# A change to a kernel

A Trainium2 kernel in raw Bass. Each change is traced through the code before it is run; then its result is given, and at the end why.

## The inputs

From the reference program:

~~~python
D_MODEL = 1024
BATCH = 1
SEQ = 1024
DEPTH = 2
DEC_BATCH = 8
DEC_SEQ = 8
PAST_LEN = 4096
PAGE_SIZE = 128
F32 = jnp.float32
EPS = 1e-6
N_EVEN = (DEPTH + 1) // 2
N_ODD = DEPTH // 2
GLA_HEADS = 4
GLA_DK = 64
GLA_DV = 128
GLA_RANK = 16
GLA_TAU = 16.0
GLA_CHUNK = 64
GLA_QK = GLA_HEADS * GLA_DK
GLA_VW = GLA_HEADS * GLA_DV
MLA_HEADS = 8
MLA_NOPE = 64
MLA_ROPE = 32
MLA_V = 64
MLA_QK = MLA_NOPE + MLA_ROPE
MLA_VW = MLA_HEADS * MLA_V
Q_LORA = 384
KV_LORA = 256
ROPE_THETA = 10000.0
Q_BLOCK = 128
EVEN_SPLITS = (GLA_QK, GLA_QK, GLA_VW, GLA_VW, GLA_RANK, Q_LORA, KV_LORA, MLA_ROPE, MLA_VW)
EVEN_IN = sum(EVEN_SPLITS)
EVEN_MIX = GLA_VW + MLA_VW
D_RNN = 1280
RNN_BLOCKS = 10
RNN_BW = D_RNN // RNN_BLOCKS
CONV_W = 4
LRU_C = 8.0
kernel_name = 'hybrid_gla_mla_rglru_step'
~~~

The reference program's inputs, by name, type and shape:

~~~text
x_prompt: float32 [1, 1024, 1024]
x_sample: float32 [8, 8, 1024]
state_gla: float32 [1, 8, 4, 64, 128]
cache_ckv: float32 [1, 320, 128, 256]
cache_kr: float32 [1, 320, 128, 32]
state_rglru_h: float32 [1, 8, 1280]
state_rglru_conv: float32 [1, 8, 3, 1280]
page_table: int32 [8, 32]
ln_even: float32 [1, 1024]
w_in_even: float32 [1, 1024, 2736]
gla_w_f2: float32 [1, 16, 256]
gla_b_f: float32 [1, 256]
gla_out_norm: float32 [1, 128]
mla_q_norm: float32 [1, 384]
mla_kv_norm: float32 [1, 256]
mla_w_uq: float32 [1, 384, 768]
mla_w_ukv: float32 [1, 256, 1024]
mla_qh_norm: float32 [1, 96]
mla_kh_norm: float32 [1, 96]
w_out_even: float32 [1, 1024, 1024]
ln_odd: float32 [1, 1024]
w_in_odd: float32 [1, 1024, 2560]
conv_w: float32 [1, 4, 1280]
conv_b: float32 [1, 1280]
rg_w_a: float32 [1, 10, 128, 128]
rg_b_a: float32 [1, 1280]
rg_w_x: float32 [1, 10, 128, 128]
rg_b_x: float32 [1, 1280]
rg_lambda: float32 [1, 1280]
w_out_odd: float32 [1, 1280, 1024]
~~~

## The kernel

This version passes the check below. Parts that the changes do not touch are left out, as marked.

~~~python
from contextlib import ExitStack
import itertools
import numpy as np
import concourse.bass as bass
from concourse import mybir
F32 = mybir.dt.float32
F32R = mybir.dt.float32r
I32 = mybir.dt.int32
ALU = mybir.AluOpType
ACT = mybir.ActivationFunctionType
X = mybir.AxisListType.X
EPS = 1e-6
P = 128
DM = 1024
KC = DM // P
SEQ = 1024
NB, NT = 8, 8
NS = NB * NT
TOK = SEQ + NS
PT = SEQ // P
TILES = PT + 1
HG, DK, DV, RANK = 4, 64, 128, 16
TAU = 16.0
CH = 64
NCH = SEQ // CH
HM, NOPE, ROPE, VD = 8, 64, 32, 64
QKD = NOPE + ROPE
QL, KVL = 384, 256
QW = HG * DK
# ... lines 30 to 36 left out
PAST, PAGE = 4096, 128
# ... lines 38 to 47 left out
HALVES = (slice(0, 64), slice(64, P))
def rows(t):
    return P if t < PT else NS
def cols(t):
    return slice(t * P, t * P + rows(t))
def over(ap, axis, n):
    a = ap.unsqueeze(axis)
    shape = list(a.shape)
    shape[axis] = n
    return a.broadcast_to(shape)
class Steps:
    def __init__(self, sem):
        self.sem, self.n = sem, 0
# ... lines 61 to 64 left out
class Core:
    def __init__(self, nc, ctx):
        self.nc, self.ctx, self.kept = nc, ctx, {}
# ... lines 68 to 70 left out
        self.pool_steps = Steps(self.sem("pool_steps"))
    def inverse_root(self, pool, x):
        return pool.tensor_tensor(x, x, self.mhalf[0:x.shape[0], :].broadcast_to(list(x.shape)), ALU.pow)
    def sem(self, name):
        handle = self.nc.alloc_semaphore(name=name, num=self.spare.pop(0) if self.spare else None)
        self.own.append(handle)
        return handle
# ... lines 78 to 87 left out
        runs = []
# ... lines 89 to 95 left out
    def sb(self, ctx, name, shape, dt=F32, side="left"):
        return ctx.enter_context(self.nc.sbuf_tensor(name, shape, dt, side=side))
    def ps(self, ctx, name, shape):
        return ctx.enter_context(self.nc.psum_tensor(name, shape, F32))
# ... lines 100 to 103 left out
    def table(ctx, name, shape, rows_of=False):
# ... lines 105 to 127 left out
        step = c.dve_steps
# ... lines 129 to 139 left out
def norm_transpose(c, layer, src, gain, xh, xl, load_constants=None, wait_constants=None, prepare=None):
# ... lines 141 to 143 left out
    with ExitStack() as ctx:
# ... lines 145 to 148 left out
        sq = c.sb(ctx, tag + "sq", [P, DM])
# ... lines 150 to 159 left out
        with nc.Block() as block:
# ... lines 161 to 170 left out
            def _(act):
# ... lines 172 to 176 left out
                def high(t):
                    n = first + t
                    act.wait_ge(gained, n + 1)
                    split_high(act, xh[:, :, cols(t)], whole[:, n % 2, :, 0:rows(t)]).then_inc(high_made, 1)
# ... lines 181 to 195 left out
            def _(dve):
# ... lines 197 to 203 left out
                for t in range(TILES):
# ... lines 205 to 208 left out
                    dve.tensor_tensor(whole[:, n % 2, :, 0:rows(t)], pt[(first + t) % 2][:, :, 0:rows(t)],
                                      over(gain[:, :], 2, rows(t)), ALU.mult).then_inc(gained, 1)
# ... lines 211 to 233 left out
def project_even(c, d, xh, xl, gla_in, qm, km, et):
    first_sem = len(c.own)
    nc = c.nc
    v, qk, fa = gla_in
    RAW, PARTS = 2, 10
    blocks = [(C_Q, 512), (C_V, VW), (C_GA, VW), (C_CQ, QL), (C_CK, KVROW), (C_GB, VW)]
    with ExitStack() as ctx:
# ... lines 241 to 267 left out
        before = {u: n for n, (u, _, _) in enumerate(spilled)}
# ... lines 269 to 273 left out
        chunks = [(KC * b + k, k, c0, n) for b, (c0, n) in enumerate(blocks) for k in range(KC)]
        last_of = {0: 3, **{b: TILES - 1 for b in range(1, 6)}}
        with nc.Block() as block:
# ... lines 277 to 287 left out
            def _(dve):
# ... lines 289 to 293 left out
                def differ(out, at):
                    for gg, ee, n in zip(pieces(g), pieces(out), (CH, NT)):
# ... lines 296 to 301 left out
                def floor(i):
                    dve.wait_ge(made, units.index(("f", i)) + 1)
                    dve.tensor_scalar(g[:, :], flat(i), c.b_f[:, i:i + 1], 0.0, ALU.add, ALU.min).then_inc(floored, 1)
                    dve.wait_ge(soft, i + 1)
                    step(dve, dve.tensor_tensor(e[:, :], g[:, :], e[:, :], ALU.subtract))
                    step(dve, dve.tensor_tensor_scan(g[:, :], resets[:, :], e[:, :], 0.0, ALU.mult, ALU.add))
                    dve.sem_inc(summed, 1)
# ... lines 309 to 311 left out
                    dve.tensor_tensor(qm[:, i, :], qk[:, i, :], qm[:, i, :], ALU.mult).then_inc(scaled, 1)
                    dve.wait_ge(exped, 4 * i + 2)
                    dve.tensor_tensor(km[:, i, :], qk[:, 2 + i, :], km[:, i, :], ALU.mult).then_inc(scaled, 1)
                    dve.wait_ge(exped, 4 * i + 3)
                    dve.wait_ge(scaled, 4 * i + 2)
                    dve.tensor_tensor(qk[:, i, :], qk[:, i, :], e[:, :], ALU.mult).then_inc(scaled, 1)
                    for ee, n, dst in zip(pieces(e), (CH, NT), (et[:, i, 0:NCH], et[:, i, NCH:])):
                        step(dve, dve.tensor_copy(dst.unsqueeze(2), ee[:, :, n - 1:n]))
                    dve.wait_ge(exped, 4 * i + 4)
                    dve.tensor_tensor(qk[:, 2 + i, :], qk[:, 2 + i, :], end[:, :], ALU.mult).then_inc(scaled, 1)
# ... lines 322 to 329 left out
            def _(pe):
                for u, (b, i) in enumerate(units):
# ... lines 332 to 334 left out
                    if b == "f":
                        pe.wait_ge(decay_in, 32)
                        pe.wait_ge(kept, 5)
                        for j, (t0, n) in enumerate(NSPLIT):
                            mm = pe.matmul(z[:, j, 0:n], wf2[:, i * P:(i + 1) * P], fa[:, t0:t0 + n], start=True, stop=True)
                    elif b in (0, "fa"):
                        for k in range(KC):
# ... lines 342 to 346 left out
                            for part, (w, x) in enumerate(((high, xh), (high, xl), (low, xh))):
                                for j, (t0, n) in enumerate(THIRDS):
# ... lines 349 to 352 left out
                    else:
                        n = blocks[b][1]
                        for k in range(KC):
# ... lines 356 to 358 left out
                            for part, (x, w) in enumerate(((xh, wh), (xh, wl), (xl, wh))):
                                mm = pe.matmul(z[0:rows(i), 0, 0:n], x[:, k, cols(i)], w[:, m % PARTS, 0:n],
# ... lines 361 to 364 left out
                    if b in last_of and i == last_of[b]:
                        pe.wait_ge(made, u + 1)
                        pe.sem_inc(w_used, 1)
            @block.scalar
            def _(act):
# ... lines 370 to 396 left out
                act.activation(fh[:, KC * RANK:], c.ones[:, :], ACT.Copy, scale=0.0)
# ... lines 398 to 401 left out
                for u, (b, i) in enumerate(units):
# ... lines 403 to 410 left out
                    elif b in (0, "fa"):
                        m = P if b == 0 else RANK
                        dst = qk[:, i, :] if b == 0 else fa[:, :]
                        scale = DK ** -0.5 if b == 0 and i < 2 else 1.0
                        act.activation(dst[:, 0:2 * third].rearrange("p (a n) -> p a n", a=2), z[0:m, 0:2, 0:third],
                                       ACT.Copy, scale=scale)
                        act.activation(dst[:, 2 * third:], z[0:m, 2, 0:TOK - 2 * third], ACT.Copy, scale=scale)\
                           .then_inc(kept, 1)
                    else:
# ... lines 420 to 427 left out
                        done = act.activation(dst, z[0:r, 0, 0:blocks[b][1]], ACT.Silu if b in (2, 5) else ACT.Copy)
                        done.then_inc(kept, 1)
                        if b >= 2:
                            act.wait_ge(kept, u + 1)
                            name, lo, hi = places[b]
                            act.dma_start(d[name][cols(i), lo:hi], dst).then_inc(stored[n % 2], 16)
# ... lines 434 to 441 left out
def gla(c, d, big, ga, v, qk, qm, km, et, cqk, lat):
    first_sem = len(c.own)
    nc = c.nc
    with ExitStack() as ctx:
        csq = c.sb(ctx, "csq", [P, QL])
        cm = c.sb(ctx, "gla_causal", [P, P])
        cms = c.sb(ctx, "gla_causal_s", [NS, NS])
# ... lines 449 to 479 stand in the diff
                for dst, name in ((cm, "gla_causal"), (cms, "gla_causal_s"), (rm, "gla_rows")):
                    sp.dma_start(dst[:, :], d[name]).then_inc(masks_in, 16)
                for t in range(TILES):
# ... lines 483 to 511 stand in the diff
                    mm.then_inc(k_made, 1)
                def updates(t):
                    pe.wait_ge(k_kept, t + 1)
# ... lines 515 to 521 stand in the diff
                            mm = pe.matmul(pu[n % 2][w, h // 2, :], k_tok[s, t % 2, h * DK:(h + 1) * DK],
                                           v[s, t, h * DV:(h + 1) * DV], start=True, stop=True)
# ... lines 524 to 554 stand in the diff
                    if t + 1 < PT:
# ... lines 556 to 577 stand in the diff
                                       v[0:NS, PT, h * DV:(h + 1) * DV], start=True, stop=True)
                    mm.then_inc(u_made, 1)
# ... lines 580 to 590 stand in the diff
                    pool.tensor_tensor(g4, g4, over(c.out_norm[0:rows(t), :], 1, HG), ALU.mult).then_inc(ga_scaled, 1)
                gates(0)
                gates(1)
                for t in range(TILES):
                    if t + 2 < TILES:
                        gates(t + 2)
                    r = r4[0:rows(t), t, :]
                    pool.wait_ge(o_summed, t + 1)
                    c.pool_steps(pool, pool.tensor_scalar(r, r, EPS, None, ALU.add))
                    c.inverse_root(pool, r).then_inc(o_rooted, 1)
                pool.wait_ge(latents_squared, 1)
                c.pool_steps(pool, pool.tensor_scalar(lat[:, 0:PT, 0:2], lat[:, 0:PT, 0:2], EPS, None, ALU.add))
                c.pool_steps(pool, pool.tensor_scalar(lat[0:NS, PT:, 0:2], lat[0:NS, PT:, 0:2], EPS, None, ALU.add))
                for m in (lat[:, 0:PT, 0:2], lat[0:NS, PT:, 0:2]):
                    c.pool_steps(pool, pool.tensor_tensor(m, m, over(c.mhalf[0:m.shape[0], :], 1, m.shape[1])
                                                          .broadcast_to(list(m.shape)), ALU.pow))
            @block.scalar
            def _(act):
                for t in range(TILES):
                    r = rows(t)
                    act.wait_ge(tile_in[t // 3], 96)
                    for i, (a, b) in enumerate(((0, QL), (QL, QL + KVL), (QL + KVL, QL + KVROW))):
                        n = (QL, KVL, QKD)[i]
                        c.act_steps(act, act.activation(csq[0:r, 0:b - a], cqk[0:r, t, a:b], ACT.Square,
# ... lines 615 to 638 stand in the diff
                    step(dve, dve.scalar_tensor_tensor(out=a_sb[0:r, t % 2, 0:HG:2, 0:r], in0=pa[0][0:r, :, 0:r],
                                                       scalar=3e38, in1=over(mask[0:r, :], 1, 2),
                                                       op0=ALU.min, op1=ALU.mult))
# ... lines 642 to 667 stand in the diff
                    dve.tensor_reduce(r4[0:r, t, :], sq[0:r, :].rearrange("p (h n) -> p h n", h=HG), X, ALU.add)\
                       .then_inc(o_summed, 1)
                def finish(t):
                    r = rows(t)
                    dve.wait_ge(o_rooted, t + 1)
# ... lines 673 to 683 stand in the diff
                    keep(t + 1)
                    if t >= 1:
# ... lines 686 to 692 stand in the diff
                        last.then_inc(z_made, 1)
# ... lines 694 to 700 stand in the diff
                last.then_inc(zk_made, 1)
                finish(PT - 1)
                sums(PT)
                dve.wait_ge(o_made, TILES)
                for b in range(NB):
                    state(NCH + b)
                finish(PT)
    c.retire(first_sem)
def rotate(dve, step, out, x, a, b, rot, each=False):
    n, h = x.shape[1], ROPE // 2
    def r(lo, hi):
        return rot[:, :, lo:hi] if each else over(rot[:, lo:hi], 1, n)
# ... lines 713 to 715 left out
    return dve.tensor_tensor(out, a, b, ALU.add)
def mla_heads(c, d, cqk, lat, QT, QS, KT, VB):
    first_sem = len(c.own)
    nc = c.nc
    with ExitStack() as ctx:
# ... lines 721 to 731 left out
        pt = c.ps(ctx, "mla_pt", [P, HM, P])
        pq = c.ps(ctx, "mla_pq", [P, 2, 512])
        pkv = c.ps(ctx, "mla_pkv", [P, 2, 512])
        ph = c.ps(ctx, "mla_ph", [P, HM, P])
# ... lines 736 to 741 left out
        state_out = c.shared("gla_state_out")
        h_summed, h_rooted = c.sem("h_summed"), c.sem("h_rooted")
        def kv4(n):
            return pkv[0:n, :, :].rearrange("p a (h w) -> p a h w", w=NOPE + VD)
        def four(ap):
            return ap.rearrange("p (a h) w -> p a h w", a=2)
# ... lines 748 to 754 stand in the diff
                    sp.wait_ge(cn_made, t + 1)
                    dst = d["ckv_p"][cols(t), :] if t < PT else d["ckv_s"]
                    sp.dma_start(dst, cqk[0:rows(t), t, QL:QL + KVL]).then_inc(ckv_out, 16)
                sp.wait_ge(ckv_out, 16 * TILES)
            @block.tensor
            def _(pe):
# ... lines 761 to 808 left out
                        heads(t - 1, min(t + 2, TILES))
                heads(PT, TILES)
            @block.gpsimd
            def _(pool):
                for t in range(TILES):
                    pool.wait_ge(h_summed, t + 1)
# ... lines 815 to 821 stand in the diff
                        act.wait_ge(qkv_made, t - 1)
                    act.activation(cT[:, t % 2, :, 0:rows(t)], pt[:, 0:5, 0:rows(t)], ACT.Copy).then_inc(ct_kept, 1)
                def heads(t):
                    act.wait_ge(q_turned, t + 1)
                    act.activation(QT[:, :, cols(t)] if t < PT else QS[:, :, :], ph[0:QKD, :, 0:rows(t)], ACT.Copy)\
                       .then_inc(QT_kept, 1)
                    if t < PT:
                        act.wait_ge(k_turned, t + 1)
                        act.activation(KT[:, :, cols(t)], pt[0:QKD, :, 0:rows(t)], ACT.Copy).then_inc(KT_kept, 1)
                latents(0)
                for t in range(TILES):
# ... lines 833 to 840 left out
                    act.activation(four(q[0:r, t % 2]), pq4, ACT.Copy)
                    act.activation(four(sqq[0:r, :, :]), pq4, ACT.Square, scale=QKD ** -0.5).then_inc(q_kept, 1)
                    if t + 1 < TILES:
                        latents(t + 1)
                    if t < PT:
                        act.activation(VB[0:r, t, :].rearrange("p (a h w) -> p a h w", a=2, w=VD),
                                       kv4(r)[:, :, :, NOPE:], ACT.Copy)
                    act.activation(four(sqk[0:r, :, :]), kv4(r)[:, :, :, 0:NOPE], ACT.Square, scale=QKD ** -0.5)
                    act.activation(four(k[0:r, t % 2, :, 0:NOPE]), kv4(r)[:, :, :, 0:NOPE], ACT.Copy).then_inc(kv_kept, 1)
# ... lines 850 to 853 left out
            def _(dve):
                step = c.dve_steps
                def latents(t):
                    r = rows(t)
                    dve.scalar_tensor_tensor(out=cqk[0:r, t, 0:QL], in0=cqk[0:r, t, 0:QL], scalar=lat[0:r, t, 0:1],
                                             in1=c.q_norm[0:r, :], op0=ALU.mult, op1=ALU.mult)
                    ckv = cqk[0:r, t, QL:QL + KVL]
                    dve.scalar_tensor_tensor(out=ckv, in0=ckv, scalar=lat[0:r, t, 1:2],
# ... lines 862 to 868 stand in the diff
                    step(dve, dve.tensor_tensor(g, cqk[0:r, tt, QL + KVL:], over(c.kh_norm[0:r, NOPE:], 1, n), ALU.mult))
                    step(dve, rotate(dve, step, g, g, ta[0:r, 0:n, :], tb[0:r, 0:n, :], c.rot[0:r, tt, :], True))
                for t in range(TILES):
                    r = rows(t)
                    qt, kt = q[0:r, t % 2], k[0:r, t % 2]
# ... lines 874 to 877 left out
                    step(dve, dve.tensor_reduce(rq, sqq[0:r, :, :], X, ALU.add))
                    step(dve, dve.tensor_scalar(rq, rq, EPS, None, ALU.add))
                    dve.wait_ge(kv_kept, t + 1)
                    step(dve, dve.tensor_reduce(rk, sqk[0:r, :, :], X, ALU.add))
                    dve.tensor_scalar(rk, rk, lat[0:r, t, 2:3], EPS, ALU.add, ALU.add).then_inc(h_summed, 1)
                    step(dve, dve.tensor_tensor(qt, qt, over(c.gq[0:r, :], 1, HM), ALU.mult))
                    dve.wait_ge(h_rooted, t + 1)
                    step(dve, dve.tensor_tensor(qt, qt, over(rq, 2, QKD), ALU.mult))
                    step(dve, rotate(dve, step, qt[:, :, NOPE:], qt[:, :, NOPE:], ta[0:r, :, :], tb[0:r, :, :],
                                     c.rot[0:r, t, :]))
                    if t < PT:
                        dve.tensor_tensor(kt[:, :, 0:NOPE], kt[:, :, 0:NOPE], over(rk, 2, NOPE), ALU.mult)
                        step(dve, dve.tensor_tensor(kt[:, :, NOPE:], over(krr[0:r, t, :], 1, HM), over(rk, 2, ROPE),
# ... lines 891 to 897 left out
                    dve.sem_inc(heads_made, 1)
    c.retire(first_sem)
def prompt_attention(c, d, big, QT, KT, VB, gb, wk, nmask):
# ... lines 901 to 906 left out
    last_of = {i: n for n, (i, h) in enumerate(units)}
# ... lines 908 to 920 left out
    with ExitStack() as ctx:
# ... lines 922 to 927 left out
        s = [c.ps(ctx, f"att_s{i}", [P, 2 * 512]) for i in range(2)]
        pt = [c.ps(ctx, f"att_pt{i}", [P, 4, P]) for i in range(2)]
        po = [c.ps(ctx, f"att_po{i}", [P, 512]) for i in range(2)]
# ... lines 931 to 942 left out
        with nc.Block() as block:
# ... lines 944 to 950 left out
            def _(pe):
                def score(n):
# ... lines 953 to 955 left out
                    for e in range(HEADS[i]):
                        for a in range(0, (i + 1) * P, 512):
                            w = min(512, (i + 1) * P - a)
                            mm = pe.matmul(heads(n)[:, e, a:a + w], QT[:, h + e, cols(i)], KT[:, h + e, a:a + w],
# ... lines 960 to 975 left out
                def value(n):
# ... lines 977 to 979 left out
                    for at in parts[n]:
                        pe.wait_ge(t_kept, p_before[at + 1])
                        _, lo, hi = order[at]
                        for b in range(lo, hi):
                            e, j = blocks[n][b]
                            mm = pe.matmul(po[n % 2][:, (e - h) * VD:(e - h + 1) * VD], prT[:, n % 2, b, :],
# ... lines 986 to 1006 left out
            def _(act):
                def keep_out(i):
                    act.wait_ge(o_turned, PT - i)
                    act.activation(big[:, 4:8, cols(i)], pt[outs[i] % 2][:, :, :], ACT.Copy).then_inc(o_kept, 1)
                for n, (i, h) in enumerate(units):
# ... lines 1012 to 1027 left out
            def _(dve):
                step = c.dve_steps
                dve.wait_ge(att_in, 32)
                def biggest(n):
# ... lines 1032 to 1034 left out
                    step(dve, dve.tensor_tensor(diag, diag, over(causal[:, :], 1, HEADS[i]), ALU.add))
# ... lines 1036 to 1071 left out
def page_queries(c, d, QS, wk, nmask, WQ, qhl, QR, M, ACC, table, rotp, cp, kr, pages_in):
    first_sem = len(c.own)
    nc = c.nc
    with ExitStack() as ctx:
# ... lines 1076 to 1093 left out
        with nc.Block() as block:
# ... lines 1095 to 1152 left out
            def _(act):
                step = c.act_steps
                act.wait_ge(pe_done, 1)
                act.activation(wkT[:, :, :], p4[0:NOPE, :, :], ACT.Copy).then_inc(act_done, 1)
                act.wait_ge(pe_done, 3)
                step(act, act.activation(ckT[:, :, :], pc[:, 0:2, :], ACT.Copy))
                act.activation(krT[:, :], pc[0:ROPE, 2, :], ACT.Copy).then_inc(act_done, 1)
# ... lines 1160 to 1165 left out
            def _(dve):
                step = c.dve_steps
                dve.tensor_copy(rep[:, :, :, :], over(c.qs_tok[:, :, NOPE:], 2, GP)).then_inc(dve_done, 1)
# ... lines 1169 to 1183 left out
                dve.sem_inc(parts_made, 1)
# ... lines 1185 to 1190 left out
                dve.sem_inc(dve_done, 1)
# ... lines 1192 to 1195 left out
                dve.sem_inc(queries_split, 1)
# ... lines 1197 to 1200 left out
                dve.tensor_tensor(sn[:, :, :].rearrange("p b n -> p (b n)"), sn[:, :, :].rearrange("p b n -> p (b n)"),
                                  nmask[:, :], ALU.add).then_inc(dve_done, 1)
# ... lines 1203 to 1216 left out
def paged(c, d, WQ, qhl, QR, M, ACC, table, rotp, cp, kr, pages_in):
# ... lines 1218 to 1231 left out
    with ExitStack() as ctx:
# ... lines 1233 to 1239 left out
        sq = c.sb(ctx, "sq_p", [P, 2, HM, NOPE])
# ... lines 1241 to 1253 left out
        pk = [c.ps(ctx, f"pg_k{i}", [P, 2, 512]) for i in range(2)]
        prs = c.ps(ctx, "pg_r", [P, 512])
        po = c.ps(ctx, "pg_o", [P, 512])
# ... lines 1257 to 1269 left out
        with nc.Block() as block:
# ... lines 1271 to 1278 left out
            def _(pool):
# ... lines 1280 to 1286 left out
                def keys(g):
# ... lines 1288 to 1300 left out
                    pool.sem_inc(rotated, 1)
# ... lines 1302 to 1310 left out
            def _(pe):
# ... lines 1312 to 1354 left out
                def after(b, l):
                    if l == AT["turn"]:
# ... lines 1357 to 1359 left out
                        pe.transpose(po[0:HQ, 0:P], mg[:, 0, :], c.ident[:, :]).then_inc(max_turned, 1)
                    if l == AT["spread"]:
                        pe.wait_ge(diag_made, b + 1)
                        pe.matmul(po[:, P:P + HQ], c.ones[0:HQ, :], dg[:, :], start=True, stop=True).then_inc(spread, 1)
# ... lines 1364 to 1366 left out
                    if l == AT["fold"]:
                        pe.wait_ge(values_kept, b + 1)
                        pe.matmul(po[0:HQ, 0:KVL + 1], fold[:, :], av[:, :], start=True, stop=True).then_inc(folded, 1)
# ... lines 1370 to 1386 left out
            def _(act):
                def keep_keys(g):
# ... lines 1389 to 1391 left out
                    act.activation(krT[:, g % 2, :], turned_keys, ACT.Copy).then_inc(krT_kept, 1)
                def high(p):
# ... lines 1394 to 1396 left out
                    act.activation(ch[:, p % CS, :, :], pc[p % 2][:, :, :], ACT.Copy).then_inc(high_kept, 1)
                def squares(p):
# ... lines 1399 to 1402 left out
                    act.activation(sq[:, p % 2, :, :].rearrange("p (a h) w -> p a (h w)", a=2), pk[p % 2][:, :, 0:WIDE],
                                   ACT.Square, scale=QKD ** -0.5).then_inc(squared, 1)
                    if l == 0 and b >= 2:
                        act.wait_ge(valued, U * (b - 1))
                    act.activation(s1[:, b % 2, l, :].rearrange("p (a n) -> p a n", a=2), pk[p % 2][:, :, WIDE:WIDE + HQ // 2],
                                   ACT.Copy).then_inc(scores_kept, 1)
                def after(b, l):
# ... lines 1410 to 1416 left out
                    if l == AT["keep"]:
# ... lines 1418 to 1420 left out
                        act.activation(av[:, :], po[:, 0:KVL + 1], ACT.Copy).then_inc(values_kept, 1)
# ... lines 1422 to 1435 left out
            def _(dve):
# ... lines 1437 to 1440 left out
                dve.sem_inc(prepared, 1)
# ... lines 1442 to 1445 left out
                def sums(p):
                    dve.wait_ge(squared, p + 1)
                    dve.tensor_reduce(ss[:, p // NPG % 2, p % NPG, :], sq[:, p % 2, :, :], X, ALU.add).then_inc(summed, 1)
# ... lines 1449 to 1460 left out
                def after(b, l):
# ... lines 1462 to 1482 left out
                    if l in AT["biggest"]:
# ... lines 1484 to 1489 left out
                        else:
# ... lines 1491 to 1494 left out
                            dve.sem_inc(mg_made, 1)
# ... lines 1496 to 1505 left out
                    if l in AT["shift"]:
                        dve.wait_ge(spread, b + 1)
                        part = quarter(s, AT["shift"].index(l))
                        dve.tensor_tensor(part, part, over(po[:, P:P + HQ], 1, Q4), ALU.subtract).then_inc(shifted, 1)
                    if l == AT["add"]:
                        dve.wait_ge(folded, b + 1)
                        dve.wait_ge(corr_made, b + 1)
                        dve.scalar_tensor_tensor(out=ACC[:, b + 1, :], in0=ACC[:, b + 1, :], scalar=corr[:, b % 2:b % 2 + 1],
                                                 in1=po[0:HQ, 0:KVL + 1], op0=ALU.mult, op1=ALU.add).then_inc(added, 1)
# ... lines 1515 to 1529 left out
def finish_even(c, d, big, wk, ACC, w, residual, result, gain, first):
# ... lines 1531 to 1534 left out
    with ExitStack() as ctx:
# ... lines 1536 to 1549 left out
        py = [c.ps(ctx, f"out0_py{i}", [P, 2, 512]) for i in range(2)]
        p4 = c.ps(ctx, "po_4", [P, 2, 512])
        pv = c.ps(ctx, "po_v", [P, 512])
        px = c.ps(ctx, "po_x", [P, 4, NS])
# ... lines 1554 to 1563 left out
        with nc.Block() as block:
# ... lines 1565 to 1645 left out
            def _(act):
                def x(t):
# ... lines 1648 to 1651 left out
                    split_high(act, xh[:, t % 2, :, 0:rows(t)], big[:, :, cols(t)]).then_inc(x_high, 1)
# ... lines 1653 to 1657 left out
                for t in range(TILES):
# ... lines 1659 to 1666 left out
                    act.sem_inc(n_squared, 1)
                    act.wait_ge(n_rooted, t + 1)
                    act.activation(xn[0:r, :], y[0:r, t % 2, :], ACT.Copy, scale=ri[0:r, t:t + 1]).then_inc(normed, 1)
            @block.vector
            def _(dve):
# ... lines 1672 to 1690 left out
                def gains(t):
                    r = rows(t)
                    dve.wait_ge(n_turned, t + 1)
                    dve.tensor_tensor(big[:, :, cols(t)], p4.rearrange("p a (k n) -> p (a k) n", n=P)[:, :, 0:r],
                                      over(gain[:, :], 2, r), ALU.mult).then_inc(gained, 1)
                x(1)
                for t in range(TILES):
# ... lines 1698 to 1706 left out
                    dve.tensor_tensor(y[0:r, t % 2, :], py[t % 2][0:r, :, :].rearrange("p a n -> p (a n)"),
                                      xs[0:r, t % 2, :], ALU.add).then_inc(summed, 1)
# ... lines 1709 to 1714 left out
                    if t == 2:
                        dve.wait_ge(ob_turned, 1)
                        dve.tensor_copy(big[:, 4:8, SEQ:TOK], px[:, :, :]).then_inc(sample_made, 1)
                gains(PT)
def rglru_and_out(c, d, xh, xl, x, yT, first, w8, w, residual, result):
    nc = c.nc
    HIST = CW - 1
    with ExitStack() as ctx:
# ... lines 1723 to 1751 left out
        u_kept, g_kept, conv, a_made = c.sem("u_kept"), c.sem("g_kept"), c.sem("conv"), c.sem("rg_a_made")
# ... lines 1753 to 1778 left out
        with nc.Block() as block:
            @block.sync
            def _(sp):
# ... lines 1782 to 1807 left out
                sp.wait_ge(a_made, 2 * RB)
# ... lines 1809 to 1822 left out
            def _(pool):
# ... lines 1824 to 1840 left out
                pool.tensor_copy(xoh[0][:, 0:LAST, :], yT[:, 0:LAST, cols(0)]).then_inc(x01_high, 1)
                pool.wait_ge(x01_high, 1)
                split_low(pool, xol[0][:, 0:LAST, :], yT[:, 0:LAST, cols(0)], xoh[0][:, 0:LAST, :]).then_inc(x01_low, 1)
# ... lines 1844 to 1847 left out
                pool.tensor_copy(xoh[1][:, 0:LAST, :], yT[:, 0:LAST, cols(1)]).then_inc(x01_high, 1)
                pool.wait_ge(x01_high, 2)
                split_low(pool, xol[1][:, 0:LAST, :], yT[:, 0:LAST, cols(1)], xoh[1][:, 0:LAST, :]).then_inc(x01_low, 1)
# ... lines 1851 to 1903 left out
            def _(act):
# ... lines 1905 to 1914 left out
                with act.Fori(0, RB // 2) as i:
                    for s in range(2):
# ... lines 1917 to 1922 left out
                        act.activation(up[:, HIST + 2 * third:], pz[0][:, 2, 0:last], ACT.Copy).then_inc(u_kept, 1)
# ... lines 1924 to 1933 left out
                        act.activation(a[:, :], r[:, :], ACT.Exp, scale=sp8[:, 0, bass.ds(n, 1)]).then_inc(a_made, 1)
                        act.activation(th[:, :], r[:, :], ACT.Tanh, scale=sp8[:, 1, bass.ds(n, 1)]).then_inc(a_made, 1)
# ... lines 1936 to 1942 left out
                for t in range(2):
                    split_high(act, xoh[t][:, LAST, :], yT[:, LAST, cols(t)]).then_inc(xo_high, 1)
                for t in range(2, TILES):
                    act.wait_ge(made_o, t - 1)
                    split_high(act, xoh[t % 2][:, :, 0:rows(t)], yT[:, :, cols(t)]).then_inc(xo_high, 1)
            @block.vector
            def _(dve):
                step = c.dve_steps
                dve.sem_inc(w_low, 2)
                dve.sem_inc(y_made, 2)
                dve.sem_inc(u_kept, 1)
                dve.sem_inc(g_kept, 1)
                dve.sem_inc(gates, 2)
# ... lines 1956 to 1975 left out
                dve.sem_inc(prep, 1)
# ... lines 1977 to 1979 left out
                def chain(i, s, then=False):
# ... lines 1981 to 2007 left out
                    if then:
                        dve.sem_inc(up_free, 1)
                        for q in range(EARLY, 6):
                            low(q)
                    dve.wait_ge(a_made, 2 * n + 2)
# ... lines 2013 to 2016 left out
                    dve.sem_inc(b_in, 1)
# ... lines 2018 to 2047 left out
                for t in range(2):
                    dve.wait_ge(xo_high, t + 1)
                    split_low(dve, xol[t][:, LAST, :], yT[:, LAST, cols(t)], xoh[t][:, LAST, :]).then_inc(xo_low, 1)
                for t in range(TILES):
# ... lines 2052 to 2056 left out
                    dve.tensor_tensor(y[t % 2][0:m, 0:DM], pz[t % 2][0:m, 0:2, :].rearrange("p a n -> p (a n)"),
                                      res[t % 2][0:m, 0:DM], ALU.add).then_inc(summed, 1)
# ... lines 2059 to 2061 left out
def program(nc, d):
    with ExitStack() as outer:
# ... lines 2064 to 2070 left out
        both = outer.enter_context(ExitStack())
        with ExitStack() as layer:
            constants_of = constants_in_sbuf(c, d, layer)
            with ExitStack() as even:
                lasting = even.enter_context(ExitStack())
                sample = even.enter_context(ExitStack())
                with ExitStack() as m:
                    lat = c.sb(m, "latent_roots", [P, TILES, 3])
                    with ExitStack() as g:
                        v = c.sb(g, "v", [P, TILES, VW])
                        qk = c.sb(g, "qk", [P, 4, TOK])
# ... lines 2082 to 2084 left out
                        et = c.sb(g, "et", [P, 2, NCH + NB])
# ... lines 2086 to 2092 left out
                        big = c.sb(both, "big", [P, KC, TOK], F32, "right")
# ... lines 2094 to 2134 left out
def constants():
# ... lines 2136 to 2141 left out
    pos = np.concatenate([np.arange(SEQ), PAST + np.arange(NS) % NT, np.zeros(P - NS)])
    p = np.arange(P)
    s = np.arange(NS)
    same = (s[:, None] // NT) == (s[None, :] // NT)
# ... lines 2146 to 2212 left out
~~~

## The check

Each version is built for the chip and then run in the instruction-level simulator with its race detector on. The run must end, and the outputs must be finite and agree with the reference within bounds. A version can fail by a data race, a semaphore race, a deadlock, NaN or inf, wrong values, a read of memory that it has not written, or a refusal by the build. The simulator fills memory that was never written with NaN and refuses most reads of bytes that still belong to an earlier tile.

## Change 1, to the kernel above

~~~diff
--- before.py
+++ after.py
@@ -449,31 +449,36 @@
         rm = c.sb(ctx, "gla_row_mask", [NS, NB])
         a_sb = c.sb(ctx, "a_sb", [P, 2, HG, P])
         k_tok = c.sb(ctx, "k_tok", [P, 2, QW])
-        S = c.sb(ctx, "S", [P, 4, 2, 2, DV])
-        S0 = c.sb(ctx, "S0", [P, NB, 2, 2, DV])
+        S = c.sb(ctx, "S", [P, 4, 2, DV])
+        S0 = c.sb(ctx, "S0", [P, NB, 2, DV])
         sq = c.sb(ctx, "gla_sq", [P, VW])
         o = c.sb(ctx, "gla_o", [P, 2, VW])
         r4 = c.sb(ctx, "gla_r4", [P, TILES, HG])
         qz = c.sb(ctx, "gla_qz", [P, 2, NB, NS])
         kz = c.sb(ctx, "gla_kz", [NS, NB, QW])
-        pa = [c.ps(ctx, f"pa{i}", [P, 2, P]) for i in range(2)]
-        pk = c.ps(ctx, "pk", [P, QW])
-        pu = [c.ps(ctx, f"pu{i}", [P, 2, DV]) for i in range(2)]
-        pos = [c.ps(ctx, f"po{i}", [P, HG, DV]) for i in range(2)]
-        px = c.ps(ctx, "px", [P, HG, P])
+        pak = [c.ps(ctx, f"pa{i}", [P, 4, P]) for i in range(2)]
+        pa, pk = [z[:, 0:2, :] for z in pak], pak[0][:, 2:4, :].rearrange("p a n -> p (a n)")
+        pu = [c.ps(ctx, f"pu{i}", [P, 4, DV])[:, 0:2, :] for i in range(2)]
+        pos = c.ps(ctx, "gla_po", [P, 2, 2, 512])
         gla_in, masks_in = c.sem("gla_in"), c.sem("gla_masks_in")
-        a_made, a_kept = c.sem("a_made"), c.sem("a_kept")
+        a_kept = c.sem("a_kept")
         k_made, k_kept = c.sem("k_made"), c.sem("k_kept")
         u_made, s_made = c.sem("u_made"), c.sem("s_made")
         z_made, zk_made = c.sem("z_made"), c.sem("zk_made")
         o_made, o_squared, o_done = c.sem("o_made"), c.sem("o_squared"), c.sem("o_done")
         x_made, x_kept = c.sem("gx_made"), c.sem("gx_kept")
         state_out = c.shared("gla_state_out")
-        s_zeroed, ga_scaled = c.sem("s_zeroed"), c.sem("ga_scaled")
+        q_zeroed, ga_scaled = c.sem("q_zeroed"), c.sem("ga_scaled")
         tile_in = [c.sem(f"gla_tile_in{i}") for i in range(3)]
         o_summed, o_rooted = c.sem("o_summed"), c.sem("o_rooted")
         latents_squared = c.sem("latents_squared")
         NC = NCH + NB
+        def out_of(t):
+            return pos[:, :, t % 2, 0:2 * DV].rearrange("p a (i n) -> p a i n", i=2)
+        def turned_of(t):
+            return pos[:, 0, t % 2, :].rearrange("p (h n) -> p h n", h=HG)
+        def heads_of(ap):
+            return ap.rearrange("p (i a) n -> p a i n", a=2)
         with nc.Block() as block:
             @block.sync
             def _(sp):
@@ -483,29 +488,23 @@
                     r = rows(t)
                     sp.dma_start(ga[0:r, t, :], d["ga"][cols(t), :]).then_inc(tile_in[t // 3], 16)
                     sp.dma_start(cqk[0:r, t, :], d["cqk"][cols(t), :]).then_inc(tile_in[t // 3], 16)
-                sp.wait_ge(s_zeroed, 2)
-                for i, w in enumerate(HALVES):
-                    sp.dma_start(S0[w, :, :, i, :], d["state_gla"][w]).then_inc(gla_in, 16)
+                sp.dma_start(S0[:, :, :, :], d["state_gla"]).then_inc(gla_in, 16)
                 for part in tile_in:
                     sp.wait_ge(part, 96)
                 sp.dma_start(d["kr_p"].rearrange("(t p) n -> p t n", p=P), cqk[:, 0:PT, QL + KVL:]).then_inc(state_out, 16)
                 sp.dma_start(d["kr_s"], cqk[0:NS, PT, QL + KVL:]).then_inc(state_out, 16)
-                sp.wait_ge(s_made, 4 * NC)
-                for i, w in enumerate(HALVES):
-                    sp.dma_start(d["gla_state"][w, 0], S[w, NCH % 4, :, i, :]).then_inc(state_out, 16)
-                    sp.dma_start(d["gla_state"][w, 1:], S0[w, :, :, i, :]).then_inc(state_out, 16)
+                sp.wait_ge(s_made, 2 * NC)
+                sp.dma_start(d["gla_state"][:, 0], S[:, NCH % 4, :, :]).then_inc(state_out, 16)
+                sp.dma_start(d["gla_state"][:, 1:], S0[:, :, :, :]).then_inc(state_out, 16)
             @block.tensor
             def _(pe):
                 def scores(t):
                     if t >= 1:
-                        pe.wait_ge(a_kept, t)
+                        pe.wait_ge(k_kept, t)
                     for h in range(HG):
                         w = HALVES[h % 2]
                         mm = pe.matmul(pa[h % 2][0:rows(t), h // 2, 0:rows(t)], km[w, h // 2, cols(t)],
                                        qm[w, h // 2, cols(t)], start=True, stop=True)
-                    mm.then_inc(a_made, 1)
-                    if t >= 1:
-                        pe.wait_ge(k_kept, t)
                     for i in range(2):
                         mm = pe.transpose(pk[0:rows(t), i * P:(i + 1) * P], qk[:, 2 + i, cols(t)],
                                           c.ident[:, :])
@@ -515,7 +514,7 @@
                     for par in range(2):
                         n = 2 * t + par
                         if n >= 2:
-                            pe.wait_ge(s_made, 4 * (n - 1))
+                            pe.wait_ge(s_made, 2 * (n - 1))
                         s = slice(par * CH, par * CH + CH)
                         for h in range(HG):
                             w = HALVES[h % 2]
@@ -524,31 +523,30 @@
                         mm.then_inc(u_made, 1)
                 def turn(t):
                     pe.wait_ge(o_done, t + 1)
-                    if t >= 1:
-                        pe.wait_ge(x_kept, t)
                     for h in range(HG):
-                        mm = pe.transpose(px[:, h, 0:rows(t)], o[0:rows(t), t % 2, h * DV:(h + 1) * DV],
+                        mm = pe.transpose(turned_of(t)[:, h, 0:rows(t)], o[0:rows(t), t % 2, h * DV:(h + 1) * DV],
                                           c.ident[0:rows(t), 0:rows(t)])
                     mm.then_inc(x_made, 1)
                 scores(0)
                 updates(0)
                 for t in range(PT):
                     scores(t + 1)
-                    po = pos[t % 2]
+                    po = out_of(t)
                     pe.wait_ge(a_kept, t + 1)
                     if t >= 2:
-                        pe.wait_ge(o_done, t - 1)
-                    pe.wait_ge(s_made, 4 * (2 * t + 1))
+                        pe.wait_ge(x_kept, t - 1)
                     for h in range(HG):
-                        pe.matmul(po[:, h, :], a_sb[:, t % 2, h, :], v[:, t, h * DV:(h + 1) * DV],
-                                  start=(h == 0), stop=True, skip_group_check=True)
+                        pe.matmul(po[:, h % 2, h // 2, :], a_sb[:, t % 2, h, :], v[:, t, h * DV:(h + 1) * DV],
+                                  start=(h < 2), stop=True, skip_group_check=True)
+                    pe.wait_ge(s_made, 2 * (2 * t + 1))
                     for par in range(2):
                         n = 2 * t + par
                         if n:
                             for i in range(2):
-                                mm = pe.matmul(po[HALVES[par], 2 * i:2 * i + 2, :],
-                                               qk[:, i, t * P + par * CH:t * P + par * CH + CH],
-                                               S[:, n % 4, i, :, :], start=False, stop=True, skip_group_check=True)
+                                for a, w in enumerate(HALVES):
+                                    mm = pe.matmul(po[HALVES[par], a, i, :],
+                                                   qk[w, i, t * P + par * CH:t * P + par * CH + CH],
+                                                   S[w, n % 4, i, :], start=False, stop=True, skip_group_check=True)
                     mm.then_inc(o_made, 1)
                     if t >= 1:
                         turn(t - 1)
@@ -556,22 +554,23 @@
                         updates(t + 1)
                 pe.wait_ge(a_kept, PT + 1)
                 pe.wait_ge(z_made, 1)
-                po = pos[PT % 2]
-                pe.wait_ge(o_done, PT - 1)
-                pe.wait_ge(gla_in, 32)
+                po = out_of(PT)
+                pe.wait_ge(x_kept, PT - 1)
+                pe.wait_ge(gla_in, 16)
                 for i in range(2):
                     for b in range(NB):
-                        pe.matmul(po[0:NS, 2 * i:2 * i + 2, :], qz[:, i, b, :], S0[:, b, i, :, :],
-                                  start=(i == 0 and b == 0), stop=True, skip_group_check=True)
+                        for a, w in enumerate(HALVES):
+                            pe.matmul(po[0:NS, a, i, :], qz[w, i, b, :], S0[w, b, i, :],
+                                      start=(i == 0 and b == 0), stop=True, skip_group_check=True)
                 for h in range(HG):
-                    mm = pe.matmul(po[0:NS, h, :], a_sb[0:NS, PT % 2, h, 0:NS], v[0:NS, PT, h * DV:(h + 1) * DV],
+                    mm = pe.matmul(po[0:NS, h % 2, h // 2, :], a_sb[0:NS, PT % 2, h, 0:NS], v[0:NS, PT, h * DV:(h + 1) * DV],
                                    start=False, stop=True, skip_group_check=True)
                 mm.then_inc(o_made, 1)
                 turn(PT - 1)
                 pe.wait_ge(zk_made, 1)
                 for b in range(NB):
                     n = NCH + b
-                    pe.wait_ge(s_made, 4 * (n - 1))
+                    pe.wait_ge(s_made, 2 * (n - 1))
                     for h in range(HG):
                         w = HALVES[h % 2]
                         mm = pe.matmul(pu[n % 2][w, h // 2, :], kz[:, b, h * DK:(h + 1) * DK],
@@ -580,11 +579,7 @@
                 turn(PT)
             @block.gpsimd
             def _(pool):
-                c.pool_steps(pool, pool.memset(S[:, :, :, :, :], 0.0))
-                pool.sem_inc(s_zeroed, 1)
-                c.pool_steps(pool, pool.memset(qz[:, :, :, :], 0.0))
-                c.pool_steps(pool, pool.memset(S0[:, :, :, :, :], 0.0))
-                pool.sem_inc(s_zeroed, 1)
+                pool.memset(qz[:, :, :, :], 0.0).then_inc(q_zeroed, 1)
                 def gates(t):
                     g4 = ga[0:rows(t), t, :].rearrange("p (h n) -> p h n", h=HG)
                     pool.wait_ge(tile_in[t // 3], 96)
@@ -615,24 +610,24 @@
                                                         scale=n ** -0.5, accum_out=lat[0:r, t, i:i + 1]))
                     if t == PT:
                         act.sem_inc(latents_squared, 1)
-                    po = pos[t % 2]
                     act.wait_ge(o_made, t + 1)
                     if t >= 1:
                         act.wait_ge(o_summed, t)
-                    act.activation(sq[0:r, :], po[0:r, :, :].rearrange("p h n -> p (h n)"), ACT.Square,
+                    act.activation(sq[0:r, :].rearrange("p (a n) -> p a n", a=2),
+                                   pos[0:r, :, t % 2, 0:2 * DV], ACT.Square,
                                    scale=DV ** -0.5).then_inc(o_squared, 1)
                     if t >= 1:
                         act.wait_ge(x_made, t)
-                        act.activation(big[:, 0:4, cols(t - 1)], px[:, :, 0:P], ACT.Copy).then_inc(x_kept, 1)
+                        act.activation(big[:, 0:4, cols(t - 1)], turned_of(t - 1), ACT.Copy).then_inc(x_kept, 1)
                 act.wait_ge(x_made, TILES)
-                act.activation(big[:, 0:4, cols(PT)], px[:, :, 0:NS], ACT.Copy).then_inc(x_kept, 1)
+                act.activation(big[:, 0:4, cols(PT)], turned_of(PT)[:, :, 0:NS], ACT.Copy).then_inc(x_kept, 1)
             @block.vector
             def _(dve):
                 step = c.dve_steps
                 dve.wait_ge(masks_in, 48)
                 def keep(t):
                     r = rows(t)
-                    dve.wait_ge(a_made, t + 1)
+                    dve.wait_ge(k_made, t + 1)
                     if t >= 2:
                         dve.wait_ge(o_made, t - 1)
                     mask = cm if t < PT else cms
@@ -642,26 +637,24 @@
                     dve.scalar_tensor_tensor(out=a_sb[0:r, t % 2, 1:HG:2, 0:r], in0=pa[1][0:r, :, 0:r], scalar=3e38,
                                              in1=over(mask[0:r, :], 1, 2), op0=ALU.min, op1=ALU.mult)\
                        .then_inc(a_kept, 1)
-                    dve.wait_ge(k_made, t + 1)
                     if t >= 2:
                         dve.wait_ge(u_made, 2 * (t - 1))
                     dve.tensor_copy(k_tok[0:r, t % 2, :], pk[0:r, :]).then_inc(k_kept, 1)
                 def state(n):
                     dve.wait_ge(u_made, n + 1)
                     if n:
-                        dve.wait_ge(s_made, 4 * n)
+                        dve.wait_ge(s_made, 2 * n)
                     if NCH > n >= 4:
                         dve.wait_ge(o_made, (n - 4 + 1) // 2 + 1)
                     for i in range(2):
-                        for hh, w in enumerate(HALVES):
-                            if n == 0:
-                                dve.tensor_copy(S[w, 1, i, hh, :], pu[0][w, i, :]).then_inc(s_made, 1)
-                                continue
-                            old = S[w, n % 4, i, hh, :] if n < NCH else S0[w, n - NCH, i, hh, :]
-                            new = S[w, (n + 1) % 4, i, hh, :] if n < NCH else old
-                            dve.scalar_tensor_tensor(out=new, in0=old, scalar=et[w, i, n:n + 1],
-                                                     in1=pu[n % 2][w, i, :], op0=ALU.mult, op1=ALU.add)\
-                               .then_inc(s_made, 1)
+                        if n == 0:
+                            dve.tensor_copy(S[:, 1, i, :], pu[0][:, i, :]).then_inc(s_made, 1)
+                            continue
+                        old = S[:, n % 4, i, :] if n < NCH else S0[:, n - NCH, i, :]
+                        new = S[:, (n + 1) % 4, i, :] if n < NCH else old
+                        dve.scalar_tensor_tensor(out=new, in0=old, scalar=et[:, i, n:n + 1],
+                                                 in1=pu[n % 2][:, i, :], op0=ALU.mult, op1=ALU.add)\
+                           .then_inc(s_made, 1)
                 def sums(t):
                     r = rows(t)
                     dve.wait_ge(o_squared, t + 1)
@@ -673,11 +666,11 @@
                     dve.wait_ge(ga_scaled, t + 1)
                     if t >= 2:
                         dve.wait_ge(x_made, t - 1)
-                    ov = o[0:r, t % 2, :].rearrange("p (h n) -> p h n", h=HG)
-                    step(dve, dve.tensor_tensor(ov, pos[t % 2][0:r, :, :], over(r4[0:r, t, :], 2, DV), ALU.mult))
+                    ov = heads_of(o[0:r, t % 2, :].rearrange("p (h n) -> p h n", h=HG))
+                    step(dve, dve.tensor_tensor(ov, out_of(t)[0:r],
+                                                over(r4[0:r, t, :].rearrange("p (a i) -> p a i", a=2), 3, DV), ALU.mult))
                     dve.tensor_tensor(o[0:r, t % 2, :], o[0:r, t % 2, :], ga[0:r, t, :], ALU.mult).then_inc(o_done, 1)
                 keep(0)
-                dve.wait_ge(s_zeroed, 1)
                 state(0)
                 state(1)
                 for t in range(PT):
@@ -686,7 +679,7 @@
                         finish(t - 1)
                     sums(t)
                     if t == 0:
-                        dve.wait_ge(s_zeroed, 2)
+                        dve.wait_ge(q_zeroed, 1)
                         for b in range(NB):
                             last = dve.tensor_copy(qz[:, :, b, b * NT:(b + 1) * NT],
                                                    qk[:, 0:2, SEQ + b * NT:SEQ + (b + 1) * NT])
@@ -694,7 +687,7 @@
                     if t + 1 < PT:
                         state(2 * t + 2)
                         state(2 * t + 3)
-                dve.wait_ge(gla_in, 32)
+                dve.wait_ge(gla_in, 16)
                 dve.wait_ge(k_kept, TILES)
                 for b in range(NB):
                     last = dve.tensor_scalar(kz[:, b, :], k_tok[0:NS, PT % 2, :], rm[:, b:b + 1], None, ALU.mult)
@@ -748,7 +741,7 @@
         with nc.Block() as block:
             @block.sync
             def _(sp):
-                sp.wait_ge(state_out, 96)
+                sp.wait_ge(state_out, 64)
                 sp.dma_start(wuq[:, :, :], d["mla_w_uq"].rearrange("(k p) n -> p k n", p=P)).then_inc(wq_in, 16)
                 sp.dma_start(wukv[:, :, :], d["mla_w_ukv"].rearrange("(k p) n -> p k n", p=P)).then_inc(wkv_in, 16)
                 for t in range(TILES):
@@ -815,7 +808,7 @@
                     c.inverse_root(pool, rqk[0:rows(t), t % 2].rearrange("p a h -> p (a h)")).then_inc(h_rooted, 1)
             @block.scalar
             def _(act):
-                act.wait_ge(state_out, 96)
+                act.wait_ge(state_out, 64)
                 def latents(t):
                     act.wait_ge(cn_turned, t + 1)
                     if t >= 2:
@@ -862,7 +855,7 @@
                                              in1=c.kv_norm[0:r, :], op0=ALU.mult, op1=ALU.mult).then_inc(cn_made, 1)
                 latents(0)
                 latents(1)
-                dve.wait_ge(state_out, 96)
+                dve.wait_ge(state_out, 64)
                 for tt, r in ((slice(0, PT), P), (slice(PT, TILES), NS)):
                     n = tt.stop - tt.start
                     g = krr[0:r, tt, :]
~~~

### Trace

1. The hunks in order.
- `S` becomes [P,4,2,DV] and `S0` [P,NB,2,DV].
- PSUM becomes `pak` (two tiles, with `pa` and `pk` as views), `pu` padded to a bank, and `pos` [P,2,2,512], which also holds the turned outputs.
- `a_made` and `s_zeroed` go; `q_zeroed` and three view helpers come.
- SP: one load of `S0`, two state stores, the wait `2 * NC`.
- PE: waits in `scores`, `updates`, `turn` and the output loop; K=64 products with `S[w]` and `S0[w]`.
- Pool: only `qz` is zeroed.
- ACT: reads `pos` and `turned_of`.
- DVE: `keep`, `state`, `finish`, and waits on `q_zeroed` and `gla_in`.
- `mla_heads`: three waits on `state_out` fall from 96 to 64.

2. PSUM space. `pak` takes 2 × 4·128·4 = 2 × 2048 B, `pu` another 2 × 2048 B, and `pos` 2·2·512·4 = 8192 B. The sum is 16384 B, exactly eight banks, with the old `pk` and `px` gone. SBUF shrinks by 4·2·128·4 = 4096 B for `S` and 8192 B for `S0`. It fits.

3. Does `pk` inside the bank of `pa[0]` put PE against DVE? PE writes scores and transposes, and only the last transpose increments `k_made`. DVE now has `dve.wait_ge(k_made, t + 1)` before its first read of `pa`, so no transpose is left in flight. `scores(t)` starts with `pe.wait_ge(k_kept, t)`; `k_kept` comes from the copy of `pk`, issued after both reads of `pa`. VectorE is strict FIFO, and an unheld op waits for the pipe to drain as the Trainium skill's VectorE page describes. That page warns that DRAIN is no visibility fence; here the earlier ops only need to have finished reading `pa`, and their `a_sb` output is guarded by the separate `a_kept` wait. The transposes may clear the bits of bank `pak[0]`, but each score product is complete in one matmul.

4. PE row tiles in `scores`: h=0,2 use partitions 0-63 and bank `pak[0]`; h=1,3 use 64-127 and `pak[1]`. The transposes then span all rows. `updates` keeps par 0 in `pu[0]` and par 1 in `pu[1]`. No two row tiles share a bank there.

5. Output accumulation. Head h goes to bank `h % 2`, column block `h // 2`. `start=(h < 2)` fires once in each bank over all four quadrants. h=2 and h=3 find clear bits in columns 128:256 and overwrite. The `S` products have `start=False`, find set bits and add. Since h = 2i+a, `qk[w, i]` with `S[w, n % 4, i]` is head 2i+a, written to `po[..., a, i, :]`, the same place. At t=0, n=0 is skipped and n=1 supplies `mm`. The old off-diagonal zeros added nothing, so the sum is unchanged.

6. Row tiles in `po`: a=0 is rows 0-63 into bank 0 and a=1 is rows 64-127 into bank 1, for both `par`. In the sample tile the start pair is (i=0,b=0) for each a, once per bank. Then the `a_sb` products have K=64 on rows 0-63 for every h, so h=1 writes bank a=1 after (b=7,a=1) wrote it from rows 64-127. Can these overlap? Between them stands h=0 on rows 0-63, itself behind (b=7,a=0) on those rows, each streaming 128 columns. MATMULs start and complete in program order, and h=1 must follow h=0 through the same rows, so a full stream separates it from a product that started beside (b=7,a=0). This is narrow, but no overlap follows from it.

7. Reuse of `pos`. `out_of(t)` lies in banks (0,t%2) and (1,t%2); `turned_of(t)` overlays bank (0,t%2). `turn(t)` waits `o_done` t+1, which `finish(t)` gives after reading `out_of(t)`; `finish` follows `o_rooted`, `o_summed` and `o_squared`, so ACT has read it too. Then `out_of(t+2)` waits `x_kept`: t=2 waits 1 (turned 0 copied), t=5 waits 4 (turned 3), PT=8 waits 7 (turned 6). Bank (1,t%2) is covered because `turn` waited on `o_done`. The dropped `x_kept` wait in `turn` guarded the single `px`; turned 0 and turned 1 now sit in different banks.

8. Does this wait close a cycle? PE at t=5 needs `x_kept` 4, from ACT's step 4. That needs `o_made` 5, `o_summed` 4 and `x_made` 4, where `turn(3)` ran in PE iteration 4. `turn(3)` needs `o_done` 4, from DVE loop 4, after `keep(5)`, whose `k_made` 6 comes from `scores(5)`, in PE iteration 4 before `turn(3)`. At the end, `turn(7)` needs `finish(PT - 1)`, which follows the `kz` ops; `finish(PT)` follows the states and feeds `turn(PT)`. The chain is acyclic.

9. Counts of `s_made`, two per chunk. `updates` waits 2(n-1): n=2 waits 2 (state 0, `pu[0]` free), and n=15 waits 28. The output at t waits 2(2t+1): t=0 waits 2 (slot 1 made by state 0), and t=7 waits 30 (state 14 made chunk 15's input). The `a_sb` products moved ahead of this wait read no `S`. State n waits 2n. SP waits 2·24=48, the total. The slot overwrite keeps its `o_made` wait: n=4 overwrites slot 1, read in tile 0, and waits 1.

10. Unwritten bytes. S slot 0 is first read at n=4, after state 3 wrote slot 4%4=0; n=0 copies to slot 1 over all 128 partitions. `pu[:, i]` is filled on both halves by heads 2i and 2i+1. `S0` is filled by one DMA; the old halves used `d["state_gla"][w]`, so the full shape matches. It gives 16, and PE and DVE wait 16. `qz` is zeroed and DVE waits `q_zeroed` 1. With no memset left on `S0`, nothing in the block must precede that DMA. Whether an earlier block still reads those bytes rests on left-out lines.

11. Order of the heads. `sq` is now (a,i,n), so `r4` column j is a·2+i. `finish` views `r4` as `p (a i)`, the output as `p a i n`, and `o` as `(i a)` permuted. Column j=1 (a=0,i=1) is head 2 and multiplies `o` columns 256:384. These operands have three free dims, which the `s3s3d3_tt` layout with three 3-D patterns holds; one input is in PSUM. `turned_of` keeps natural h, as `big[:, 0:4]` expects.

12. `state_out`: kr_p, kr_s and two stores give 64; the printed waits in SP, ACT and DVE all say 64. S0's output store follows `s_made` 48. DVE state 16 rewrites `S0` only after `o_made` TILES, so PE has read the old one.

13. Weighing. Nothing failing turned up. The riskiest new access is `out_of(t)` over a bank that just held `turned_of(t-2)`, and `pe.wait_ge(x_kept, t - 1)` closes it. The row-tile handover at h=1 in the sample tile and the early `S0` load leave some doubt. The forecast is a pass.

Verdict before the run: it passes the check (chance of passing: 86 in 100).

### Result

The version failed with a data race.

~~~text
PsumBankConflict: PSUM bank conflict (core 0): PE WRITE(gla_po) and the earlier PE WRITE(gla_po) both use PSUM bank 6, partitions 0-31, and nothing orders them: the earlier instruction is PE instruction #1788 and engine PE is only synchronized with PE instructions through #1756. PSUM collision: two Tensor Engine matmuls from different row tiles (stationary operands at SBUF partitions 64 and 0, tiling mode 64x64) write the same PSUM bank quadrant (partitions 0-63 and 0-63) without ordering. The PE array runs different row tiles of one tiling mode concurrently; on trn2 this is NRT error 1004 (PSUM_COLLISION) at 4 or more fp32 columns per matmul and silently wrong sums at 1-2 columns.
Prior Instruction I-2964 :  PE Matmult out=[dt.float32@gla_po_set+1152:[[2048, 64], [1, 128]]] in=[dt.float32@S0_set+132992:[[2048, 64], [1, 128]], dt.float32@gla_qz_set+66496:[[1024, 64], [1, 64]]] start_tensor_calc=False stop_tensor_calc=True tile_size=(64, 64) tile_position=(64, 0) 
Current Instruction I-2966 :  PE Matmult out=[dt.float32@gla_po_set+1024:[[2048, 64], [1, 128]]] in=[dt.float32@v_set+4224:[[4608, 64], [1, 128]], dt.float32@a_sb_set+128:[[1024, 64], [1, 64]]] start_tensor_calc=False stop_tensor_calc=True tile_size=(64, 64) tile_position=(0, 0) 
~~~

## Trying a fix

Step 6 looked at this pair and dismissed it. Prior I-2964 is the last `S0` product: 132992 = 64·2048 + 1920 gives b=7, i=1, and output 1152 gives a=1, from row tile (64, 0). Current I-2966 is the `a_sb` product of h=1: `v` offset 4224 = 8·512 + 128, output 1024, also a=1, from (0, 0) because its operands start at partition 0, and in the 64x64 tiling mode because NS is 64. Both use bank 4 + 2 = 6. The change's K=64 products `qz[w, i, b, :]` set it off. Queue order, and h=0 standing between, do not keep row tiles apart. A completion wait between the `S0` products and the `a_sb` products is needed; it covers h=3 too. In the prompt tiles the `a_sb` products have K=128, and each half of `S` keeps its own bank.

~~~diff
--- before.py
+++ after.py
@@ -466,4 +466,5 @@
         u_made, s_made = c.sem("u_made"), c.sem("s_made")
         z_made, zk_made = c.sem("z_made"), c.sem("zk_made")
+        s0_added = c.sem("s0_added")
         o_made, o_squared, o_done = c.sem("o_made"), c.sem("o_squared"), c.sem("o_done")
         x_made, x_kept = c.sem("gx_made"), c.sem("gx_kept")
@@ -561,6 +562,8 @@
                     for b in range(NB):
                         for a, w in enumerate(HALVES):
-                            pe.matmul(po[0:NS, a, i, :], qz[w, i, b, :], S0[w, b, i, :],
-                                      start=(i == 0 and b == 0), stop=True, skip_group_check=True)
+                            mm = pe.matmul(po[0:NS, a, i, :], qz[w, i, b, :], S0[w, b, i, :],
+                                           start=(i == 0 and b == 0), stop=True, skip_group_check=True)
+                mm.then_inc(s0_added, 1)
+                pe.wait_ge(s0_added, 1)
                 for h in range(HG):
                     mm = pe.matmul(po[0:NS, h % 2, h // 2, :], a_sb[0:NS, PT % 2, h, 0:NS], v[0:NS, PT, h * DV:(h + 1) * DV],
~~~

The increment sits on I-2964 itself, the last product from rows 64-127, and PE waits for it before any `a_sb` product of the sample tile, so h=1 and h=3 find bank 6 free. The count is one increment and one wait, with no cycle. The new semaphore replaces one of the two that the change removed. The remaining risk is a later fault in the sample states, the turns or `mla_heads`, which the first message hid. Chance of passing: 88 in 100.

The patched version passed the check.

The run confirms that one completion wait between the `S0` products and the `a_sb` products clears the collision, and that the check finds no later fault behind it; the patched version was not run on a chip. The patch cures the fault and keeps the change whole. Because the wait stands before h=0, it also holds back h=0, which writes the other bank from the same row tile as the products before it there and needs no wait.

## Why change 1 failed

The rule, from the Trainium skill's PSUM page: two TensorE writes from different row tiles of one tiling mode may not share a bank and quadrant unless software orders them.

The kernel before the change used full 128-row `qz` and `S0` products, so of the products written to `po` in the sample tile only the `a_sb` products, on rows 0-63, came from a 64-row tile.

The increment fires on completion of the product that carries it, and matmuls complete in program order, so one increment on the last of the 32 products covers them all.

A chip is at risk too: the same page gives error 1004 at 4 or more columns, and these products have 128. Whether this exact pair overlaps in time on a chip was not measured.

The trace in hindsight. Step 6 went wrong. It found the very pair, then closed it with "a full stream separates it from a product that started beside (b=7,a=0)" and "no overlap follows from it". That is an estimate of timing offered as an order. It assumed that queueing behind h=0 on rows 0-63 also orders h=1 against rows 64-127, and that in-order completion keeps the writes apart, although different row tiles run concurrently.

The printed code showed it: a=1 uses `w` = rows 64-127, h=1 uses `a_sb[0:NS, ...]`, both write `po[0:NS, 1, ...]`, and no `wait_ge` stands between. Step 13 then carried the handover as mere doubt and ranked the `x_kept` reuse as riskiest. Step 3 also misreports the Trainium skill's VectorE page when it says that "an unheld op waits for the pipe to drain": on that page it is a held instruction that starts only when every earlier one has finished, and one that is not held starts earlier. The order of the `pa[1]` read before the `pk` copy rests on the strict FIFO queue, and the check raised nothing there. The reuse in step 7 and the counts in steps 2, 9 and 12 hold, and the patched version passed with them unchanged.

To carry over. When a full-height matmul is split into 64-row products, list the row tile and quadrants of every write to each bank that the products use; where two writes from different row tiles of one tiling mode share a bank and a quadrant, require a wait on completion, direct or through another engine, or an explicit drain between them, not an estimate of stream time.
